# A change to a kernel

A Trainium2 kernel in Tile. Each change is traced through the code before it is run; then its result is given, and at the end why.

## The inputs

From the reference program:

~~~python
D_MODEL = 1024
BATCH = 1
SEQ = 1024
DEPTH = 1
DEC_BATCH = 1
DEC_SEQ = 64
PAST_LEN = 512
CHUNK = 64
N_META = 16
HEAD_DIM = 64
D_ATT = D_MODEL // 2
D_CONV = D_MODEL - D_ATT
N_HEADS = D_ATT // HEAD_DIM
N_KV = 2
GROUP = N_HEADS // N_KV
KV_DIM = N_KV * HEAD_DIM
WINDOW = 128
BAND_CHUNKS = -(-WINDOW // CHUNK) + 1
CONV_W = 31
RMS_EPS = 1e-6
LN_EPS = 1e-5
ATTN_SCALE = HEAD_DIM ** -0.5
SPLIT_IDX = [D_ATT, D_ATT + KV_DIM, D_ATT + 2 * KV_DIM, 2 * D_ATT + 2 * KV_DIM,
             2 * D_ATT + 2 * KV_DIM + 2 * D_CONV]
D_IN = 2 * D_ATT + 2 * KV_DIM + 3 * D_CONV
kernel_name = "hymba_swa_sink_conformer_conv_stream_step"
_drawn_inputs = setup_inputs
def setup_inputs(seed: int = 0) -> dict:
    key = jax.random.key(seed)
    ks = jax.random.split(key, 18)
    rows = min(WINDOW, PAST_LEN)
    f32 = jnp.float32
    nrm = lambda k, shp: jax.random.normal(k, shp, f32)
    return {
        "x_prompt": nrm(ks[0], (BATCH, SEQ, D_MODEL)),
        "x_sample": nrm(ks[1], (DEC_BATCH, DEC_SEQ, D_MODEL)),
        "cache_k": nrm(ks[2], (DEPTH, DEC_BATCH, rows, N_KV, HEAD_DIM)),
        "cache_v": nrm(ks[3], (DEPTH, DEC_BATCH, rows, N_KV, HEAD_DIM)),
        "state_conv": 0.5 * nrm(ks[4], (DEPTH, DEC_BATCH, CONV_W - 1, D_CONV)),
        "meta_tokens": nrm(ks[5], (N_META, D_MODEL)),
        "g_pre": 1.0 + 0.05 * nrm(ks[6], (DEPTH, D_MODEL)),
        "w_in": nrm(ks[7], (DEPTH, D_MODEL, D_IN)) * D_MODEL ** -0.5,
        "sinks": 0.5 * nrm(ks[8], (DEPTH, N_HEADS)),
        "g_att": 1.0 + 0.05 * nrm(ks[9], (DEPTH, D_ATT)),
        "conv_w": nrm(ks[10], (DEPTH, CONV_W, D_CONV)) * CONV_W ** -0.5,
        "ln_g": 1.0 + 0.05 * nrm(ks[11], (DEPTH, D_CONV)),
        "ln_b": 0.02 * nrm(ks[12], (DEPTH, D_CONV)),
        "w_pw": nrm(ks[13], (DEPTH, D_CONV, D_CONV)) * D_CONV ** -0.5,
        "g_conv": 1.0 + 0.05 * nrm(ks[14], (DEPTH, D_CONV)),
        "w_out": nrm(ks[15], (DEPTH, D_ATT + D_CONV, D_MODEL)) * (D_ATT + D_CONV) ** -0.5,
        "g_post": 1.0 + 0.05 * nrm(ks[16], (DEPTH, D_MODEL)),
    }
def setup_inputs(seed=0):
    import zlib
    import numpy as np
    out = dict(_drawn_inputs(seed))
    spreads = {}
    factors = {'sinks': 8.0, 'ln_b': 5.586}
    for name, (base, spread) in spreads.items():
        noise = np.random.default_rng([zlib.crc32(name.encode()), seed]).standard_normal(out[name].shape)
        drawn = base * np.exp(spread * noise) if base else spread * noise
        out[name] = __import__('jax').numpy.asarray(drawn.astype(out[name].dtype))
    for name, factor in factors.items():
        out[name] = (out[name] * factor).astype(out[name].dtype)
    return out
~~~

## The kernel

This version passes the check below. Lines that stand in the diff are not repeated here, as marked.

~~~python
from contextlib import ExitStack, contextmanager
import numpy as np
import concourse.bass as bass
import concourse.tile as tile
from concourse import mybir
from concourse.masks import make_identity
from concourse._compat import with_exitstack
F32 = mybir.dt.float32
F32R = mybir.dt.float32r
AF = mybir.ActivationFunctionType
ALU = mybir.AluOpType
P = 128
D = 1024
SEQ = 1024
DEC = 64
META = 16
NTOK = SEQ + DEC + META
NQ = SEQ + DEC
KT = D // P
HD = 64
NH = 8
W = 31
LEFT = W - 1
UW = LEFT + SEQ + LEFT + DEC
HW = UW - LEFT
SOFF = SEQ + LEFT
CH = ((0, 384), (384, 768), (768, NTOK))
LNC = ((0, 280), (280, 560), (560, 840), (840, HW))
NCHUNK = SEQ // HD
NKEY = 192 + META + 1
RMS_EPS = 1e-6
LN_EPS = 1e-5
QT, AT, BT, GAT, GBT = 0, 4, 8, 12, 16
KM, VM = 20, 21
@with_exitstack
def layer_kernel(ctx: ExitStack, tc: tile.TileContext, x, w_in, w_pw, w_out, vec, g_post,
                 bias_in, cache_kT, cache_k, cache_v, stateT,
                 y_p, y_s, nk_p, nv_p, nc_p, nk_s, nv_s, nc_s):
    nc = tc.nc
    @contextmanager
    def prio(p):
        old = tc.cur_priority
# ... lines 43 to 48 stand in the diff
    m4 = ctx.enter_context(tc.tile_pool(name="m4", bufs=2))
    sm = ctx.enter_context(tc.tile_pool(name="sm", bufs=2))
    psum = ctx.enter_context(tc.tile_pool(name="psum", bufs=1, space=bass.MemoryType.PSUM))
    def ps_tile(tag, bufs, name):
        return psum.tile([P, 512], F32, tag=tag, bufs=bufs, name=name)
    def chunks(ap):
        return ap.rearrange("p (c q) -> p c q", q=HD)
    def mm_ps(name):
# ... lines 57 to 62 stand in the diff
    nc.vector.memset(ones_m, 1.0 / 512.0)
    mhalf = const.tile([P, 1], F32, name="mhalf")
    nc.vector.memset(mhalf, -0.5)
    eps_ln = const.tile([P, 1], F32, name="eps_ln")
    nc.vector.memset(eps_ln, LN_EPS)
    warm = const.tile([P, 1], F32, name="warm")
    nc.scalar.activation(warm, mhalf, AF.Sigmoid)
    vt = const.tile([P, 28 + 4 * W], F32, name="vec_t")
    bias = const.tile([P, 4, NKEY], F32, name="bias")
    kw = [const.tile([P, NKEY], F32, name=f"kw{i}") for i in range(3)]
    vB = [const.tile([P, P], F32, name=f"vB{i}") for i in range(2)]
    vcache = const.tile([P, P], F32, name="vcache")
    kTb = const.tile([P, NTOK], F32, name="kTb")
    vTb = const.tile([P, NTOK], F32, name="vTb")
    qb = const.tile([P, NCHUNK + 1, 4, HD], F32, name="qb")
    H = const.tile([P, 4, HW], F32, name="H")
    sqc = const.tile([P, HW], F32, name="sqc")
    ra = const.tile([P, 9], F32, name="ra")
    rc = const.tile([P, 9], F32, name="rc")
    g_pre = vt[:, 0:8]
    g_ac = vt[:, 8:16]
    ln_g = vt[:, 16:20]
    ln_b = vt[:, 20:24]
    snk = vt[:, 24:28]
    def conv_w(i, j):
        return vt[:, 28 + i * W + j:29 + i * W + j]
    def load_w(src, name):
        raw = wp.tile([P, KT, P], F32, tag="wraw", bufs=2, name=f"wraw{name}")
        nc.sync.dma_start(raw, src.rearrange("p (k c) -> p k c", k=KT))
        hi = wp.tile([P, KT, P], F32R, tag="whi", name=f"whi{name}")
        lo = wp.tile([P, KT, P], F32R, tag="wlo", name=f"wlo{name}")
        nc.scalar.activation(hi, raw, AF.Copy)
        nc.gpsimd.tensor_tensor(out=lo, in0=raw, in1=hi.bitcast(F32), op=ALU.subtract)
        return hi, lo
    def load_in(mi):
        return load_w(w_in[mi], f"{mi}")
    def xrows(T):
        return P if T < 8 else NTOK - 8 * P
    xT = []
    xis = {}
    def load_x(T):
        r = xrows(T)
        xi = slot(("T", "P", "B")[T % 3], f"x{T}", (P, D))
        nc.sync.dma_start(xi[:r], x[T * P:T * P + r])
        xis[T] = xi
    def rstd_of(dst, ss, r, n):
        nc.vector.tensor_scalar(out=ss[:r, 0:1], in0=ss[:r, 0:1], scalar1=1.0 / n, scalar2=RMS_EPS,
                                op0=ALU.mult, op1=ALU.add)
        nc.gpsimd.tensor_tensor(out=dst[:r], in0=ss[:r, 0:1], in1=mhalf[:r], op=ALU.pow)
# ... lines 112 to 158 stand in the diff
            s, e = max(c0, a), min(c1, b)
            if s < e:
# ... lines 161 to 185 stand in the diff
        nc.sync.dma_start(nc_s[:, i * P:(i + 1) * P], so[:LEFT, P:2 * P])
    def conv(i):
        u = us[i]
        h = H[:, i, :]
        nc.vector.tensor_scalar(out=h, in0=u[:, 0:HW], scalar1=conv_w(i, 0), scalar2=None,
                                op0=ALU.mult)
# ... lines 192 to 217 stand in the diff
            nc.scalar.activation(H[:, i, a:b], H[:, i, a:b], AF.Silu, scale=ln_g[:, i:i + 1],
                                 bias=ln_b[:, i:i + 1])
    def pointwise(n, wpw):
        a, b = LNC[n]
        w = b - a
        hc = H[:, :, a:b]
        zh = slot("T", f"zh{n}", (P, 4, 280), F32R)
        zl = slot("P", f"zl{n}", (P, 4, 280), F32R)
        nc.scalar.activation(zh[:, :, :w], hc, AF.Copy)
        nc.vector.tensor_tensor(out=zl[:, :, :w], in0=hc, in1=zh[:, :, :w].bitcast(F32),
                                op=ALU.subtract)
        for m in range(4):
            hi, lo = wpw[m // 2]
            off = 4 * (m % 2)
# ... lines 232 to 238 stand in the diff
                if m == 0:
                    nc.scalar.activation(sqc[:, a:b], ps[:, :w], AF.Square)
                else:
                    t = sm.tile([P, 384], F32, tag="gate", bufs=4, name=f"csq{n}_{m}")
                    nc.scalar.activation(t[:, :w], ps[:, :w], AF.Square)
# ... lines 244 to 256 stand in the diff
        t0 = c * HD
        if sample:
            kt = kw[2]
            nc.gpsimd.tensor_copy(kt[:, P:192], kTb[:, SEQ:NQ])
# ... lines 261 to 283 stand in the diff
            for g in range(2):
                i = 2 * g + j
                nc.vector.tensor_tensor_reduce(
                    out=T[:, i, lo:], in0=sps[g][:, j * 256 + lo:j * 256 + NKEY],
                    in1=bias[:, i, lo:], scale=-0.125, scalar=3.0e38, op0=ALU.add, op1=ALU.min,
                    accum_out=st[:, i:i + 1])
                nc.scalar.activation(T[:, i, lo:], T[:, i, lo:], AF.Exp, scale=-1.0,
                                     bias=st[:, i:i + 1], accum_out=st[:, 4 + i:5 + i])
        nc.vector.reciprocal(st[:, 8:12], st[:, 4:8])
# ... lines 293 to 318 stand in the diff
        if Tt not in asq:
            asq[Tt] = sm.tile([P, 4, P], F32, tag="asq", bufs=2, name=f"asq{Tt}")
        o = (c % 2) * HD
        nc.scalar.activation(asq[Tt][:, :, o:o + HD], av4, AF.Square)
        if c % 2 or sample:
            w = HD if sample else P
# ... lines 325 to 368 stand in the diff
                                scalar2=None, op0=ALU.mult)
    nc.scalar.dma_start(kw[2][:, 0:P], cache_kT)
# ... lines 371 to 390 stand in the diff
    nc.sync.dma_start(nk_p, so[:, 0:P])
# ... lines 392 to 428 stand in the diff
    wo = {}
    order = [4, 5, 6, 7, 0, 1, 2, 3]
    for pz in range(3):
        ks = order[3 * pz:3 * pz + 3]
        bt = bigp.tile([P, len(ks), 2, D], F32R, tag=f"big{pz}", name=f"wo{pz}")
        for i, k in enumerate(ks):
            raw = wp.tile([P, KT * P], F32, tag="wraw", bufs=2, name=f"woraw{k}")
            nc.sync.dma_start(raw, w_out[k])
            hi = bt[:, i, 0, :]
            lo = bt[:, i, 1, :]
            nc.scalar.activation(hi, raw, AF.Copy, scale=g_ac[:, k:k + 1])
            nc.vector.scalar_tensor_tensor(out=lo, in0=raw, scalar=g_ac[:, k:k + 1],
                                           in1=hi.bitcast(F32), op0=ALU.mult, op1=ALU.subtract)
            wo[k] = (hi, lo)
    gp = slot("B", "gpost", (P, D))
    nc.sync.dma_start(gp, g_post.broadcast_to([P, D]))
    for T in range(9):
        r = P if T < 8 else HD
        t0 = T * P
        h0 = T * P if T < 8 else SOFF
# ... lines 449 to 455 stand in the diff
            d = mh[:, 4 * half:4 * half + 4, :r]
            dl = ml[:, 4 * half:4 * half + 4, :r]
            if half:
                src = H[:, :, h0:h0 + r]
            else:
                src = qb[:, 2 * T:2 * T + r // HD].rearrange("p c t q -> p t c q")
                d = d.rearrange("p t (c q) -> p t c q", q=HD)
                dl = dl.rearrange("p t (c q) -> p t c q", q=HD)
            nc.scalar.activation(d, src, AF.Copy)
            nc.vector.tensor_tensor(out=dl, in0=src, in1=d.bitcast(F32), op=ALU.subtract)
        xi = slot("T", f"xr{T}", (P, D))
        nc.sync.dma_start(xi[:r], x[t0:t0 + r])
        y = slot("B", f"y{T}", (P, D))
        ss = sm.tile([P, 3], F32, tag="yss", bufs=3, name=f"yss{T}")
        for j in range(2):
            for half in (1, 0):
                ps = mm_ps(f"y{T}_{j}_{half}")
# ... lines 473 to 480 stand in the diff
                        nc.scalar.activation(ys, ps[:r, :], AF.Copy, scale=rc[:r, T:T + 1])
                    else:
                        nc.vector.scalar_tensor_tensor(out=ys, in0=ps[:r, :], scalar=ra[:r, T:T + 1],
                                                       in1=ys, op0=ALU.mult, op1=ALU.add)
            nc.scalar.activation(vTb[:r, j * 512:(j + 1) * 512], ys, AF.Square, accum_out=ss[:r, j:j + 1])
            nc.vector.tensor_tensor(out=ys, in0=ys, in1=gp[:r, j * 512:(j + 1) * 512], op=ALU.mult)
        rstd_y(ss, r)
        o = slot("P", f"o{T}", (P, D))
        for j in range(2):
            js = slice(j * 512, (j + 1) * 512)
            nc.vector.scalar_tensor_tensor(out=o[:r, js], in0=y[:r, js], scalar=ss[:r, 2:3], in1=xi[:r, js],
                                           op0=ALU.mult, op1=ALU.add)
            dst = y_p[t0:t0 + r] if T < 8 else y_s
            nc.sync.dma_start(dst[:, js], o[:r, js])
_OUTS = [(1024, 1024), (64, 1024), (128, 128), (128, 128), (30, 512),
         (128, 128), (128, 128), (30, 512)]
_SHAPES = [(1, 1024, 1024), (1, 64, 1024), (1, 1, 128, 2, 64), (1, 1, 128, 2, 64),
           (1, 1, 30, 512), (1, 1, 128, 2, 64), (1, 1, 128, 2, 64), (1, 1, 30, 512)]
def _head_cols(base):
    return [np.r_[base + 64 * t:base + 64 * t + 64, base + 64 * (t + 4):base + 64 * (t + 4) + 64]
            for t in range(4)]
def _plain_cols(base, n):
    return [np.arange(base + 128 * i, base + 128 * (i + 1)) for i in range(n)]
def _layout(inputs):
    f = {k: np.asarray(v) for k, v in inputs.items()}
    x = np.concatenate([f["x_prompt"][0], f["x_sample"][0], f["meta_tokens"]], axis=0)
    w = f["w_in"][0].reshape(8, 128, -1)
    cols = (_head_cols(0) + _plain_cols(1280, 4) + _plain_cols(1792, 4) + _head_cols(768)
            + _plain_cols(2304, 4) + _plain_cols(512, 2))
    w_in = np.stack([w[:, :, c].transpose(1, 0, 2).reshape(128, 1024) for c in cols])
    hrow = np.concatenate(_head_cols(0))
    orow = np.concatenate([hrow, np.arange(512, 1024)])
    w_out = f["w_out"][0][orow].reshape(8, 128, 1024)
    pw = f["w_pw"][0].reshape(4, 128, 2, 2, 128)
    w_pw = pw.transpose(2, 1, 3, 0, 4).reshape(2, 128, 1024)
    fm = lambda a: a.reshape(-1, 128).T
    sinks = f["sinks"][0].reshape(4, 2)
    vec = np.concatenate([
        fm(f["g_pre"][0]), fm(f["g_att"][0][hrow]), fm(f["g_conv"][0]), fm(f["ln_g"][0]),
        fm(f["ln_b"][0]), np.repeat(sinks.T, 64, axis=0),
        f["conv_w"][0].reshape(31, 4, 128).transpose(2, 1, 0).reshape(128, 124)], axis=1)
    bias = np.zeros((2, 64, 4, NKEY), np.float32)
    dist = np.abs(np.arange(64)[:, None] + 128 - np.arange(192)[None, :]).astype(np.float32)
    for i in range(4):
        for h2 in range(2):
            bias[h2, :, i, :192] = -8.0 * 2.0 ** -(2 * i + h2 + 1) * dist
    st = f["state_conv"][0, 0].reshape(30, 4, 128).transpose(2, 1, 0)
    ck = f["cache_k"][0, 0].reshape(128, 128)
    cv = f["cache_v"][0, 0].reshape(128, 128)
    return [x, w_in, w_pw, w_out, vec, f["g_post"].reshape(1, 1024),
            bias.reshape(128, 4, NKEY), ck.T, ck, cv, st]
_IN_NAMES = ["x", "w_in", "w_pw", "w_out", "vec", "g_post", "bias", "cache_kT", "cache_k",
             "cache_v", "stateT"]
def kernel(**inputs):
    import concourse.bacc as _bacc
    from concourse.bass_utils import run_bass_kernel_spmd as _run
    nc = _bacc.Bacc("TRN2", target_bir_lowering=False, num_devices=1)
    arrays, args = {}, []
    for name, a in zip(_IN_NAMES, _layout(inputs)):
        a = np.ascontiguousarray(a)
        arrays[f"in_{name}_dram"] = a
        args.append(nc.dram_tensor(f"in_{name}_dram", a.shape, mybir.dt.from_np(a.dtype),
                                   kind="ExternalInput").ap())
    for i, shape in enumerate(_OUTS):
        args.append(nc.dram_tensor(f"out_{i}_dram", shape, F32, kind="ExternalOutput").ap())
    with tile.TileContext(nc) as tc:
        layer_kernel(tc, *args)
    r = _run(nc, [arrays], core_ids=[0])
    return tuple(np.asarray(r.results[0][f"out_{i}_dram"]).reshape(s) for i, s in enumerate(_SHAPES))
~~~

## The check

Each version is built for the chip and then run in the instruction-level simulator with its race detector on. The run must end, and the outputs must be finite and agree with the reference within bounds. A version can fail by a data race, a semaphore race, a deadlock, NaN or inf, wrong values, a read of memory that it has not written, or a refusal by the build. The simulator fills memory that was never written with NaN and refuses most reads of bytes that still belong to an earlier tile. Tile gives a tile its slot at its first write; tiles of one tag take their slots in the order in which the code first writes them, while other ready work may be reordered; a deadlock over slots is found when the kernel is built.

## Change 1, to the kernel above

~~~diff
--- before.py
+++ after.py
@@ -43,6 +43,10 @@
         tc.cur_priority = p
         yield
         tc.cur_priority = old
+    def mm(*a, **k):
+        return tc.keep_in_program_order(nc.tensor.matmul(*a, **k))
+    def tp(*a, **k):
+        return tc.keep_in_program_order(nc.tensor.transpose(*a, **k))
     const = ctx.enter_context(tc.tile_pool(name="const", bufs=1))
     bigp = ctx.enter_context(tc.tile_pool(name="bigp", bufs=1))
     wp = ctx.enter_context(tc.tile_pool(name="wp", bufs=2))
@@ -57,6 +61,8 @@
         return ps_tile("mm", 3, name)
     def slot(tag, name, shape=(P, 1152), dt=F32):
         return m4.tile(list(shape), dt, tag=tag, bufs=4 if tag == "B" else 2, name=name)
+    URG = -100000
+    CONV = 500000
     ident = const.tile([P, P], F32, name="ident")
     make_identity(nc, ident)
     ones_m = const.tile([P, P], F32, name="ones_m")
@@ -112,47 +118,60 @@
     def rstd_y(ss, r):
         nc.vector.tensor_tensor(out=ss[:r, 0:1], in0=ss[:r, 0:1], in1=ss[:r, 1:2], op=ALU.add)
         rstd_of(ss[:, 2:3], ss, r, D)
-    def prep_chunk(n):
+    def prep_stats(n):
         c0, c1 = CH[n]
-        xt = bigp.tile([P, KT, 2, c1 - c0], F32R, tag=f"big{n}", name=f"xT{n}")
-        xT.append(xt)
-        xns = []
+        xT.append(bigp.tile([P, KT, 2, c1 - c0], F32R, tag=f"big{n}", name=f"xT{n}"))
         for T in range(3 * n, 3 * n + 3):
             r = xrows(T)
             xi = xis[T]
             ss = sm.tile([P, 2], F32, tag="ss", bufs=3, name=f"ss{T}")
-            if T % 3 == 1:
-                nc.vector.tensor_tensor_reduce(out=kTb[:r, :D], in0=xi[:r], in1=xi[:r],
-                                               scale=1.0, scalar=0.0, op0=ALU.mult, op1=ALU.add,
-                                               accum_out=ss[:r, 0:1])
-            else:
-                nc.scalar.activation(vTb[:r, :D], xi[:r], AF.Square, accum_out=ss[:r, 0:1])
+            nc.scalar.activation(vTb[:r, :D], xi[:r], AF.Square, accum_out=ss[:r, 0:1])
             rstd_of(ss[:, 1:2], ss, r, D)
             nc.vector.tensor_scalar(out=xi[:r], in0=xi[:r], scalar1=ss[:r, 1:2], scalar2=None,
                                     op0=ALU.mult)
-            xns.append((xi, r))
-        w = c1 - c0
-        for k in range(KT):
-            ps = ps_tile("s" if k % 2 else "pt", 2, f"xps{n}_{k}")
-            for i, (xn, r) in enumerate(xns):
-                nc.tensor.transpose(ps[:, i * P:i * P + r], xn[:r, k * P:(k + 1) * P], ident[:r, :r])
-            nc.scalar.activation(xt[:, k, 0, :w], ps[:, :w], AF.Copy, scale=g_pre[:, k:k + 1])
-            nc.vector.scalar_tensor_tensor(out=xt[:, k, 1, :w], in0=ps[:, :w],
-                                           scalar=g_pre[:, k:k + 1],
-                                           in1=xt[:, k, 0, :w].bitcast(F32),
-                                           op0=ALU.mult, op1=ALU.subtract)
-    def gemm(mi, n, w):
-        hi, lo = w
+    def xps(n, k):
+        w = CH[n][1] - CH[n][0]
+        xt = xT[n]
+        ps = ps_tile("s" if k % 2 else "pt", 2, f"xps{n}_{k}")
+        for i, T in enumerate(range(3 * n, 3 * n + 3)):
+            r = xrows(T)
+            tp(ps[:, i * P:i * P + r], xis[T][:r, k * P:(k + 1) * P], ident[:r, :r])
+        nc.scalar.activation(xt[:, k, 0, :], ps[:, :w], AF.Copy, scale=g_pre[:, k:k + 1])
+        nc.vector.scalar_tensor_tensor(out=xt[:, k, 1, :], in0=ps[:, :w],
+                                       scalar=g_pre[:, k:k + 1], in1=xt[:, k, 0, :].bitcast(F32),
+                                       op0=ALU.mult, op1=ALU.subtract)
+    def unit(mi, n, w, done):
         c0, c1 = CH[n]
         if mi not in (KM, VM) and not (AT <= mi < GAT):
             c1 = min(c1, NQ)
         wd = c1 - c0
-        ps = mm_ps(f"g{mi}_{n}")
-        for k in range(KT):
-            for s, (lw, part) in enumerate(((hi, 0), (hi, 1), (lo, 0))):
-                nc.tensor.matmul(ps[:, :wd], lhsT=lw[:, k, :], rhs=xT[n][:, k, part, :wd],
-                                 start=(k == 0 and s == 0), stop=(k == KT - 1 and s == 2))
-        return ps, c0, c1
+        box = []
+        def step(k, s):
+            def go():
+                hi, lo = w()
+                if not box:
+                    box.append(mm_ps(f"g{mi}_{n}"))
+                lw, part = ((hi, 0), (hi, 1), (lo, 0))[s]
+                mm(box[0][:, :wd], lhsT=lw[:, k, :], rhs=xT[n][:, k, part, :wd],
+                   start=(k == 0 and s == 0), stop=(k == KT - 1 and s == 2))
+                if k == KT - 1 and s == 2:
+                    with prio(URG):
+                        done(box[0], n, c0, c1)
+            return go
+        return [step(k, s) for k in range(KT) for s in range(3)]
+    def lazy(mi):
+        box = []
+        def get():
+            if not box:
+                box.append(load_in(mi))
+            return box[0]
+        return get
+    queue = []
+    def fill(k):
+        for _ in range(min(k, len(queue))):
+            queue.pop(0)()
+    def drain():
+        fill(len(queue))
     def ucols(c0, c1):
         out = []
         for a, b, off in ((0, SEQ, LEFT), (SEQ, NQ, 2 * LEFT), (NQ, NTOK, LEFT - NTOK)):
@@ -161,25 +180,36 @@
                 out.append((s, e, s + off))
         return out
     us = {}
-    def glu(i, n, wa, wb):
-        if n == 0:
+    def ab_units(i):
+        wa, wb = lazy(AT + i), lazy(BT + i)
+        out = []
+        pas = {}
+        def start():
             us[i] = u = slot("B", f"u{i}")
             nc.vector.memset(u[:, 0:LEFT - META], 0.0)
             nc.sync.dma_start(u[:, LEFT + SEQ:LEFT + SEQ + LEFT], stateT[:, i, :])
-        u = us[i]
-        pa, c0, c1 = gemm(AT + i, n, wa)
-        pb, _, _ = gemm(BT + i, n, wb)
-        with prio(URG):
+        def done_a(ps, n, c0, c1):
+            pas[n] = ps
+        def done_b(pb, n, c0, c1):
+            if n == 0:
+                start()
+            u = us[i]
             sg = sm.tile([P, 384], F32, tag="gate", bufs=4, name=f"sg{i}_{n}")
             nc.scalar.activation(sg[:, :c1 - c0], pb[:, :c1 - c0], AF.Sigmoid)
             for s, e, o in ucols(c0, c1):
-                nc.vector.tensor_tensor(out=u[:, o:o + e - s], in0=pa[:, s - c0:e - c0],
+                nc.vector.tensor_tensor(out=u[:, o:o + e - s], in0=pas[n][:, s - c0:e - c0],
                                         in1=sg[:, s - c0:e - c0], op=ALU.mult)
+            if n == 2:
+                with prio(CONV + 1000 * i):
+                    conv(i)
+        for n in range(3):
+            out.append((unit(AT + i, n, wa, done_a), unit(BT + i, n, wb, done_b)))
+        return out
     def conv_outs(i):
         u = us[i]
         ps = ps_tile("pt", 2, f"uo{i}")
-        nc.tensor.transpose(ps[:LEFT, 0:P], u[:, SEQ:SEQ + LEFT], ident)
-        nc.tensor.transpose(ps[:LEFT, P:2 * P], u[:, UW - LEFT:UW], ident)
+        tp(ps[:LEFT, 0:P], u[:, SEQ:SEQ + LEFT], ident)
+        tp(ps[:LEFT, P:2 * P], u[:, UW - LEFT:UW], ident)
         so = sm.tile([P, 2 * P], F32, tag="gate", bufs=4, name=f"uso{i}")
         nc.scalar.activation(so[:LEFT], ps[:LEFT, :2 * P], AF.Copy)
         nc.sync.dma_start(nc_p[:, i * P:(i + 1) * P], so[:LEFT, 0:P])
@@ -192,26 +222,32 @@
         for j in range(1, W):
             nc.vector.scalar_tensor_tensor(out=h, in0=u[:, j:j + HW], scalar=conv_w(i, j), in1=h,
                                            op0=ALU.mult, op1=ALU.add)
-    def ln(n):
+    lnt = {}
+    def ln_mean(n):
         a, b = LNC[n]
         w = b - a
         hc = H[:, :, a:b]
-        def bc(ap):
-            return ap.unsqueeze(1).broadcast_to([P, 4, w])
-        sq = slot("T", f"lnsq{n}", (P, 4, 280))
+        sq = lnt[n] = slot("B", f"lnsq{n}", (P, 4, 280))
         nc.gpsimd.tensor_tensor(out=sq[:, 0:2, :w], in0=hc[:, 0:2], in1=hc[:, 2:4], op=ALU.add)
         nc.gpsimd.tensor_tensor(out=sq[:, 2, :w], in0=sq[:, 0, :w], in1=sq[:, 1, :w], op=ALU.add)
-        mu = ps_tile("av", 1, f"mu{n}")
-        nc.tensor.matmul(mu[:, :w], lhsT=ones_m, rhs=sq[:, 2, :w], start=True, stop=True)
-        nc.vector.tensor_tensor(out=hc, in0=hc, in1=bc(mu[:, :w]), op=ALU.subtract)
+        mu = ps_tile("pt", 2, f"mu{n}")
+        mm(mu[:, :w], lhsT=ones_m, rhs=sq[:, 2, :w], start=True, stop=True)
+        nc.vector.tensor_tensor(out=hc, in0=hc, in1=mu[:, :w].unsqueeze(1).broadcast_to([P, 4, w]),
+                                op=ALU.subtract)
         nc.scalar.activation(sq[:, :, :w], hc, AF.Square)
         nc.gpsimd.tensor_tensor(out=sq[:, 0:2, :w], in0=sq[:, 0:2, :w], in1=sq[:, 2:4, :w], op=ALU.add)
         nc.gpsimd.tensor_tensor(out=sq[:, 2, :w], in0=sq[:, 0, :w], in1=sq[:, 1, :w], op=ALU.add)
-        var = ps_tile("av", 1, f"var{n}")
-        nc.tensor.matmul(var[:, :w], lhsT=ones_m, rhs=sq[:, 2, :w], start=True, stop=True)
+    def ln_var(n):
+        a, b = LNC[n]
+        w = b - a
+        hc = H[:, :, a:b]
+        sq = lnt[n]
+        var = ps_tile("pt", 2, f"var{n}")
+        mm(var[:, :w], lhsT=ones_m, rhs=sq[:, 2, :w], start=True, stop=True)
         nc.scalar.activation(sq[:, 0, :w], var[:, :w], AF.Sqrt, bias=eps_ln)
         nc.vector.reciprocal(sq[:, 1, :w], sq[:, 0, :w])
-        nc.vector.tensor_tensor(out=hc, in0=hc, in1=bc(sq[:, 1, :w]), op=ALU.mult)
+        nc.vector.tensor_tensor(out=hc, in0=hc, in1=sq[:, 1, :w].unsqueeze(1).broadcast_to([P, 4, w]),
+                                op=ALU.mult)
     def ln_silu(n):
         a, b = LNC[n]
         for i in range(4):
@@ -232,7 +268,7 @@
             ps = mm_ps(f"pw{n}_{m}")
             for k in range(4):
                 for s, (lw, z) in enumerate(((hi, zh), (hi, zl), (lo, zh))):
-                    nc.tensor.matmul(ps[:, :w], lhsT=lw[:, off + k, :], rhs=z[:, k, :w],
+                    mm(ps[:, :w], lhsT=lw[:, off + k, :], rhs=z[:, k, :w],
                                      start=(k == 0 and s == 0), stop=(k == 3 and s == 2))
             with prio(URG):
                 nc.vector.tensor_copy(H[:, m, a:b], ps[:, :w])
@@ -244,13 +280,15 @@
                     nc.gpsimd.tensor_tensor(out=sqc[:, a:b], in0=sqc[:, a:b], in1=t[:, :w], op=ALU.add)
     def row_rstd(src, r, dst, name):
         ps = ps_tile("av", 1, name)
-        nc.tensor.matmul(ps[:r, 0:2], lhsT=src, rhs=ones_m[:, 0:2], start=True, stop=True)
+        mm(ps[:r, 0:2], lhsT=src, rhs=ones_m[:, 0:2], start=True, stop=True)
         t = sm.tile([P, 1], F32, tag="rr", bufs=2, name=name + "t")
         nc.vector.tensor_scalar(out=t[:r], in0=ps[:r, 0:1], scalar1=RMS_EPS, scalar2=None,
                                 op0=ALU.add)
         nc.gpsimd.tensor_tensor(out=dst[:r], in0=t[:r], in1=mhalf[:r], op=ALU.pow)
     asq = {}
-    def att_chunk(c):
+    kb = HD + META
+    att = {}
+    def att_scores(c):
         sample = c == NCHUNK
         lo = 0 if sample else max(0, P - HD * c)
         ka = P - lo
@@ -261,23 +299,12 @@
         else:
             kt = kw[c % 2]
             nc.gpsimd.tensor_copy(kt[:, lo:192], kTb[:, t0 - P + lo:t0 + HD])
-        vps = ps_tile("pt", 2, f"vps{c}")
-        vb = vB[c % 2]
-        if sample:
-            va = vcache
-        elif ka:
-            nc.tensor.transpose(vps[:ka, P:2 * P], vTb[:, t0 - P + lo:t0], ident)
-            va = sm.tile([P, P], F32, tag="va", bufs=2, name=f"va{c}")
-        nc.tensor.transpose(vps[:HD, 0:P], vTb[:, t0:t0 + HD], ident)
-        nc.scalar.activation(vb[:HD], vps[:HD, 0:P], AF.Copy)
-        if ka and not sample:
-            nc.scalar.activation(va[:ka], vps[:ka, P:2 * P], AF.Copy)
         sps = [ps_tile("s", 2, f"s{c}_{g}") for g in range(2)]
         for j in range(2):
             for g in range(2):
-                nc.tensor.matmul(sps[g][:, j * 256 + lo:j * 256 + NKEY],
-                                 lhsT=qb[g * HD:(g + 1) * HD, c, 2 * j:2 * j + 2, :],
-                                 rhs=kt[g * HD:(g + 1) * HD, lo:NKEY], start=True, stop=True)
+                mm(sps[g][:, j * 256 + lo:j * 256 + NKEY],
+                   lhsT=qb[g * HD:(g + 1) * HD, c, 2 * j:2 * j + 2, :],
+                   rhs=kt[g * HD:(g + 1) * HD, lo:NKEY], start=True, stop=True)
         T = slot("T", f"T{c}", (P, 4, NKEY))
         st = sm.tile([P, 12], F32, tag="st", bufs=2, name=f"st{c}")
         for j in range(2):
@@ -293,26 +320,43 @@
         for i in range(4):
             nc.vector.tensor_scalar(out=T[:, i, lo:], in0=T[:, i, lo:], scalar1=st[:, 8 + i:9 + i],
                                     scalar2=None, op0=ALU.mult)
+        att[c] = (sample, lo, ka, t0, T)
+    def att_transpose(c):
+        sample, lo, ka, t0, T = att[c]
         pt = slot("P", f"PT{c}", (P, 2, 512))
         if ka:
             pa = ps_tile("pt", 2, f"pa{c}")
             for i in range(4):
-                nc.tensor.transpose(pa[:ka, i * P:(i + 1) * P], T[:, i, lo:P], ident)
+                tp(pa[:ka, i * P:(i + 1) * P], T[:, i, lo:P], ident)
             nc.scalar.activation(pt[:ka, 0, :], pa[:ka, :], AF.Copy)
         pb = ps_tile("pt", 2, f"pb{c}")
-        kb = HD + META
         for i in range(4):
-            nc.tensor.transpose(pb[:kb, i * P:(i + 1) * P], T[:, i, P:P + kb], ident)
+            tp(pb[:kb, i * P:(i + 1) * P], T[:, i, P:P + kb], ident)
         nc.vector.tensor_copy(pt[:kb, 1, :], pb[:kb, :])
+        vps = ps_tile("av", 1, f"vps{c}")
+        vb = vB[c % 2]
+        va = None
+        if sample:
+            va = vcache
+        elif ka:
+            tp(vps[:ka, P:2 * P], vTb[:, t0 - P + lo:t0], ident)
+            va = sm.tile([P, P], F32, tag="va", bufs=2, name=f"va{c}")
+        tp(vps[:HD, 0:P], vTb[:, t0:t0 + HD], ident)
+        nc.scalar.activation(vb[:HD], vps[:HD, 0:P], AF.Copy)
+        if ka and not sample:
+            nc.scalar.activation(va[:ka], vps[:ka, P:2 * P], AF.Copy)
+        att[c] += (pt, va, vb)
+    def att_values(c):
+        sample, lo, ka, t0, T, pt, va, vb = att[c]
         av = ps_tile("av", 1, f"av{c}")
         for part in range(2):
             for g in range(2):
                 if part == 0 and ka:
-                    nc.tensor.matmul(av[g * HD:(g + 1) * HD, :256], lhsT=va[:ka, g * HD:(g + 1) * HD],
-                                     rhs=pt[:ka, 0, g * 256:(g + 1) * 256], start=True, stop=False)
+                    mm(av[g * HD:(g + 1) * HD, :256], lhsT=va[:ka, g * HD:(g + 1) * HD],
+                       rhs=pt[:ka, 0, g * 256:(g + 1) * 256], start=True, stop=False)
                 if part == 1:
-                    nc.tensor.matmul(av[g * HD:(g + 1) * HD, :256], lhsT=vb[:kb, g * HD:(g + 1) * HD],
-                                     rhs=pt[:kb, 1, g * 256:(g + 1) * 256], start=(ka == 0), stop=True)
+                    mm(av[g * HD:(g + 1) * HD, :256], lhsT=vb[:kb, g * HD:(g + 1) * HD],
+                       rhs=pt[:kb, 1, g * 256:(g + 1) * 256], start=(ka == 0), stop=True)
         av4 = av[:, :256].rearrange("p (t q) -> p t q", t=4)
         nc.scalar.activation(qb[:, c], av4, AF.Copy)
         Tt = c // 2
@@ -325,44 +369,33 @@
             s = asq[Tt]
             nc.gpsimd.tensor_tensor(out=s[:, 0:2, :w], in0=s[:, 0:2, :w], in1=s[:, 2:4, :w], op=ALU.add)
             nc.gpsimd.tensor_tensor(out=s[:, 0, :w], in0=s[:, 0, :w], in1=s[:, 1, :w], op=ALU.add)
-            row_rstd(s[:, 0, :w], w, ra[:, Tt:Tt + 1], f"ra{Tt}")
-    URG = -100000
+    def att_stats(Tt):
+        w = HD if Tt == 8 else P
+        row_rstd(asq[Tt][:, 0, :w], w, ra[:, Tt:Tt + 1], f"ra{Tt}")
     nc.scalar.dma_start(vt, vec)
-    wa = load_in(AT)
     for T in range(3):
         load_x(T)
-    wb = load_in(BT)
-    prep_chunk(0)
+    ab = ab_units(0)
+    prep_stats(0)
     for T in range(3, 6):
         load_x(T)
-    prep_chunk(1)
-    glu(0, 0, wa, wb)
+    for k in range(KT):
+        xps(0, k)
+    prep_stats(1)
     for T in range(6, 9):
         load_x(T)
-    prep_chunk(2)
-    glu(0, 1, wa, wb)
-    glu(0, 2, wa, wb)
-    conv_outs(0)
-    conv(0)
-    def do_ab(i):
-        wa, wb = load_in(AT + i), load_in(BT + i)
-        for n in range(3):
-            glu(i, n, wa, wb)
-        conv_outs(i)
-        conv(i)
-    def do_kv(mi, dst):
-        w = load_in(mi)
-        for n in range(3):
-            ps, c0, c1 = gemm(mi, n, w)
-            with prio(URG):
-                nc.scalar.activation(dst[:, c0:c1], ps[:, :c1 - c0], AF.Copy)
-    def do_q(t):
-        w = load_in(QT + t)
-        for n in range(3):
-            ps, c0, c1 = gemm(QT + t, n, w)
-            with prio(URG):
-                nc.scalar.activation(qb[:, c0 // HD:c1 // HD, t, :], chunks(ps[:, :c1 - c0]), AF.Copy)
-    do_ab(1)
+    for n in range(3):
+        ua, ub = ab[n]
+        queue.extend(ua + ub)
+        if n == 1:
+            prep_stats(2)
+        if n < 2:
+            fill(36)
+            for k in range(KT):
+                xps(n + 1, k)
+                if k % 2:
+                    fill(3)
+        drain()
     nc.scalar.dma_start(bias, bias_in)
     for t in range(4):
         nc.vector.tensor_scalar(out=bias[:, t, NKEY - 1:NKEY], in0=snk[:, t:t + 1], scalar1=8.0,
@@ -371,20 +404,60 @@
     nc.scalar.dma_start(vcache, cache_v)
     nc.scalar.dma_start(nk_s[0:64], cache_k[64:128])
     nc.scalar.dma_start(nv_s[0:64], cache_v[64:128])
-    do_kv(KM, kTb)
-    do_kv(VM, vTb)
+    def add_ab(i):
+        for ua, ub in ab_units(i):
+            queue.extend(ua + ub)
+    def add_kv(mi, dst):
+        w = lazy(mi)
+        for n in range(3):
+            queue.extend(unit(mi, n, w, lambda ps, n, c0, c1: nc.scalar.activation(
+                dst[:, c0:c1], ps[:, :c1 - c0], AF.Copy)))
+    def add_q(t):
+        w = lazy(QT + t)
+        for n in range(3):
+            queue.extend(unit(QT + t, n, w, lambda ps, n, c0, c1: nc.scalar.activation(
+                qb[:, c0 // HD:c1 // HD, t, :], chunks(ps[:, :c1 - c0]), AF.Copy)))
+    gbs = {}
+    def add_gb(t):
+        w = lazy(GBT + t)
+        def done(ps, n, c0, c1):
+            if n == 0:
+                gbs[t] = slot("B", f"gb{t}")
+            nc.scalar.activation(gbs[t][:, c0:c1], ps[:, :c1 - c0], AF.Copy)
+        for n in range(3):
+            queue.extend(unit(GBT + t, n, w, done))
+    def add_ga(t):
+        w = lazy(GAT + t)
+        def done(ps, n, c0, c1):
+            gt = sm.tile([P, 384], F32, tag="gate", bufs=4, name=f"ga{t}_{n}")
+            nc.scalar.activation(gt[:, :c1 - c0], ps[:, :c1 - c0], AF.Silu)
+            dst = qb[:, c0 // HD:c1 // HD, t, :]
+            nc.gpsimd.tensor_tensor(out=dst, in0=dst, in1=chunks(gt[:, :c1 - c0]), op=ALU.mult)
+        for n in range(3):
+            queue.extend(unit(GAT + t, n, w, done))
+    add_ab(1)
+    fill(12)
+    conv_outs(0)
+    drain()
+    add_kv(KM, kTb)
+    fill(12)
+    conv_outs(1)
+    add_kv(VM, vTb)
+    drain()
+    add_q(0)
+    fill(12)
     for i in range(3):
         nc.gpsimd.tensor_copy(kw[i][:, 192:208], kTb[:, NQ:NTOK])
         nc.gpsimd.memset(kw[i][:, 208:209], 0.0)
     mps = ps_tile("pt", 2, "mps")
-    nc.tensor.transpose(mps[:META, :P], vTb[:, NQ:NTOK], ident)
+    tp(mps[:META, :P], vTb[:, NQ:NTOK], ident)
     for i in range(2):
         nc.scalar.activation(vB[i][64:64 + META], mps[:META, :P], AF.Copy)
     ops_ = ps_tile("pt", 2, "ops")
-    nc.tensor.transpose(ops_[:, 0:P], kTb[:, SEQ - P:SEQ], ident)
-    nc.tensor.transpose(ops_[:, P:2 * P], vTb[:, SEQ - P:SEQ], ident)
-    nc.tensor.transpose(ops_[:HD, 2 * P:3 * P], kTb[:, SEQ:NQ], ident)
-    nc.tensor.transpose(ops_[:HD, 3 * P:4 * P], vTb[:, SEQ:NQ], ident)
+    tp(ops_[:, 0:P], kTb[:, SEQ - P:SEQ], ident)
+    tp(ops_[:, P:2 * P], vTb[:, SEQ - P:SEQ], ident)
+    tp(ops_[:HD, 2 * P:3 * P], kTb[:, SEQ:NQ], ident)
+    tp(ops_[:HD, 3 * P:4 * P], vTb[:, SEQ:NQ], ident)
     so = slot("P", "kvo", (P, 512))
     nc.scalar.activation(so[:, 0:256], ops_[:, 0:256], AF.Copy)
     nc.scalar.activation(so[:HD, 256:512], ops_[:HD, 256:512], AF.Copy)
@@ -392,37 +465,50 @@
     nc.sync.dma_start(nv_p, so[:, P:2 * P])
     nc.sync.dma_start(nk_s[64:128], so[:HD, 2 * P:3 * P])
     nc.sync.dma_start(nv_s[64:128], so[:HD, 3 * P:4 * P])
+    add_q(1)
+    add_ab(2)
+    drain()
+    add_q(2)
+    fill(12)
+    conv_outs(2)
+    add_q(3)
+    drain()
+    add_ab(3)
     for t in range(4):
-        do_q(t)
-    att_chunk(NCHUNK)
-    for c in range(NCHUNK):
-        att_chunk(c)
-    do_ab(2)
-    do_ab(3)
+        add_gb(t)
+    order = [NCHUNK] + list(range(NCHUNK))
+    n3 = 6 * 24
+    for i in range(len(order) + 1):
+        if i < len(order):
+            att_scores(order[i])
+        fill(8)
+        if i:
+            att_transpose(order[i - 1])
+        fill(8)
+        if i:
+            att_values(order[i - 1])
+        fill(4)
+        if i >= 2:
+            c = order[i - 2]
+            if c % 2 or c == NCHUNK:
+                att_stats(c // 2)
+        fill(6)
+        if i == 7:
+            conv_outs(3)
+    drain()
+    att_stats(7)
+    for t in range(4):
+        add_ga(t)
     for n in range(4):
-        ln(n)
-    gbs = []
-    for t in range(4):
-        w = load_in(GBT + t)
-        gt = slot("B", f"gb{t}")
-        gbs.append(gt)
-        for n in range(3):
-            ps, c0, c1 = gemm(GBT + t, n, w)
-            with prio(URG):
-                nc.scalar.activation(gt[:, c0:c1], ps[:, :c1 - c0], AF.Copy)
+        fill(24)
+        ln_mean(n)
+        fill(24)
+        ln_var(n)
+    drain()
     for n in range(4):
         ln_silu(n)
     for t in range(4):
         nc.scalar.activation(gbs[t][:, :NQ], gbs[t][:, :NQ], AF.Silu)
-    for t in range(4):
-        w = load_in(GAT + t)
-        for n in range(3):
-            ps, c0, c1 = gemm(GAT + t, n, w)
-            with prio(URG):
-                gt = sm.tile([P, 384], F32, tag="gate", bufs=4, name=f"ga{t}_{n}")
-                nc.scalar.activation(gt[:, :c1 - c0], ps[:, :c1 - c0], AF.Silu)
-            dst = qb[:, c0 // HD:c1 // HD, t, :]
-            nc.gpsimd.tensor_tensor(out=dst, in0=dst, in1=chunks(gt[:, :c1 - c0]), op=ALU.mult)
     wpw = [load_w(w_pw[mp], f"pw{mp}") for mp in range(2)]
     for n in range(4):
         pointwise(n, wpw)
@@ -449,7 +535,6 @@
         for t in range(4):
             dst = H[:, t, h0:h0 + r]
             nc.gpsimd.tensor_tensor(out=dst, in0=dst, in1=gbs[t][:, t0:t0 + r], op=ALU.mult)
-        row_rstd(sqc[:, h0:h0 + r], r, rc[:, T:T + 1], f"rc{T}")
         mh = wp.tile([P, KT, P], F32R, tag="whi", name=f"mh{T}")
         ml = wp.tile([P, KT, P], F32R, tag="wlo", name=f"ml{T}")
         for half in range(2):
@@ -473,8 +558,13 @@
                 for k in range(4 * half, 4 * half + 4):
                     hi, lo = wo[k]
                     for s, (lw, rh) in enumerate(((mh, hi), (ml, hi), (mh, lo))):
-                        nc.tensor.matmul(ps[:r, :], lhsT=lw[:, k, :r], rhs=rh[:, j * 512:(j + 1) * 512],
+                        mm(ps[:r, :], lhsT=lw[:, k, :r], rhs=rh[:, j * 512:(j + 1) * 512],
                                          start=(k == 4 * half and s == 0), stop=(k == 4 * half + 3 and s == 2))
+                if T == 0 and j == 0 and half == 1 or j == 1 and half == 0 and T < 8:
+                    Tn = T + j
+                    rn = P if Tn < 8 else HD
+                    hn = Tn * P if Tn < 8 else SOFF
+                    row_rstd(sqc[:, hn:hn + rn], rn, rc[:, Tn:Tn + 1], f"rc{Tn}")
                 ys = y[:r, j * 512:(j + 1) * 512]
                 with prio(URG):
                     if half == 1:
~~~

### Trace

1. Hunks in order.
- `mm` and `tp` wrap each matmul and transpose in `tc.keep_in_program_order`.
- `URG` moves up and `CONV` is new.
- `prep_chunk` becomes `prep_stats` plus `xps`, touching tags ss, s, pt, big{n} and `vTb`.
- `gemm` becomes `unit`, giving 24 queued steps on PSUM tag mm. `lazy`, `queue`, `fill` and `drain` are new.
- `glu` becomes `ab_units`: tag B for `u`, tag gate for `sg`, with `conv(i)` called inside `done_b`.
- `ln` becomes `ln_mean` and `ln_var`. Its scratch moves from tag T to tag B, and its PSUM from av to pt.
- `pointwise` and `row_rstd` change only to `mm`.
- `att_chunk` becomes `att_scores`, `att_transpose`, `att_values` and `att_stats`. `vps` moves from pt to av.
- The driver is rebuilt around the queue, with gb units inside the attention loop and ga units before and among ln.
- The final loop moves `row_rstd(sqc...)` to after a matmul group.

2. x tiles. Does any load wait on a transpose placed later on the ordered PE queue? T holds x0 and x3, P holds x1 and x4, B holds x2 and x5. `load_x(6)` follows all of `xps(0, k)`, so x0 is released by transposes that need only x0 to x2. x6 to x8 then feed `prep_stats(2)` at n=1 and `xps(2, k)` after it. For n=2, columns 768 to 1104 give w=336, made of 128+128+80; `ps[:, :w]` is fully written. No blockage here.

3. Units. `fill(36)` at n=0 runs 24 a steps and 12 b steps. `xps(1, k)` follows, with 3 steps after each odd k: 4*3=12, which finishes b. mm has three banks. pa0 and pb0 are read by `done_b`, and pa1 takes the third. `done_a` keeps pa until its b arrives, so at most two or three are live. `hi, lo = w()` loads on first use, AT then BT, two buffers each in whi and wlo. No step uses a pair after two newer loads. `dst` in `add_kv` is a function argument, so each lambda keeps its own.

4. `ab_units`: `start()` creates u{i} before the n=0 products. `ucols` covers prompt, sample and meta: the meta tokens land at 1088+30-1104=14, so 14..30; memset covers 0..14, stateT 1054..1084, sample 1084..1148. All of u is written. `conv(i)` runs after n=2 in trace order. `conv_outs(0)` is called after that, and `conv_outs(1)` after the drain of add_ab(1). `conv_outs(2)` follows a drain too. `conv_outs(3)` comes at i=7, after 8*26=208 steps, and u3 is complete at 144.

5. Attention. Slots T: `att_scores(order[i])` writes T while T of order[i-1] is still live, which makes two of two. The next one waits for the transposes of order[i-1], already earlier on PE. PT has two buffers and its reader is in the same trip. `vps` and `av` alternate on the single av bank; `vps` is evacuated by ScalarE before `av` needs it, with no PE work between that depends on `av`. `va` has two buffers. `vB` rows 64:80 come from `mps`, and rows :64 from each trip, so `vb[:kb]` with kb=80 is written.

6. asq: order is 16, 0, 1, ..., 15. asq[8] is created at i=1, asq[0] at i=2, and asq[1] at i=4. `att_stats(8)` runs at i=2, so its slot is free by then. `att_stats(0)` runs at i=4 for order[2]=1. At i=17, order[15]=14 is even and gives nothing; `att_stats(7)` follows the loop. Every ra column is made.

7. Moved `row_rstd`: the condition parses as (T==0, j==0, half==1) or (j==1, half==0, T<8). Column 0 is issued before its first read by `rc[:r, T:T + 1]`, and columns 1 to 8 are made in trips 0 to 7. The indices hold.

8. Tag B, four slots. First writes in code order: x2, x5, x8, u0, u1, u2, u3, gb0, gb1, gb2, gb3, then whatever `ln_mean` takes. gb positions: the queue at loop start holds 6*24=144 steps for ab3 and 4*72=288 for gb, 432 in all. The loop runs 18 trips of 8+8+4+6=26, that is 468. gb0 is first written at step 168 (i=6), gb3 at step 144+216+24=384 (i=14). Each takes a slot left by u0 to u3, whose readers are conv and conv_outs, already traced. So all four gb tiles are written before `ln_mean(0)`.

9. Then `sq = lnt[n] = slot("B", f"lnsq{n}", ...)` needs a slot. Which B tile can be released first? u0 to u3 have already handed theirs over to gb0 to gb3. Each gb tile is still to be read by `nc.scalar.activation(gbs[t][:, :NQ], gbs[t][:, :NQ], AF.Silu)` and, in all nine final trips, by `nc.gpsimd.tensor_tensor(out=dst, in0=dst, in1=gbs[t][:, t0:t0 + r], op=ALU.mult)`.

10. Does that last multiply depend on ln? `dst = H[:, t, h0:h0 + r]`, and H there is what `pointwise` copied from PSUM, from `zh` made of H after `ln_silu`, after `ln_var`, after `ln_mean`, whose first instruction writes `sq`. The cycle is lnsq0 -> slot of a gb -> final multiply -> pointwise -> ln -> lnsq0.

11. Does the starting kernel hold five B tiles as well, which would show this count to be wrong? `gp = slot("B", "gpost", ...)` also follows four live gb tiles. But the final multiplies read only H and gb and need neither `gp` nor `y`, so all nine trips of them can be issued ahead, and gb is then released. The old ln scratch was in tag T, outside B. The counts agree; only the new lnsq placement closes a loop.

12. Could lnsq0 slip in before gb3? Tags are first written in code order, so no. Even if it did, `mu` is a matmul held in program order behind gb3's matmuls, and behind ga matmuls that need mm banks; gb3's evacuation would wait for a slot that lnsq0 holds at least until `mu` runs.

13. PSUM pt for mu and var: two banks, earlier users pa, pb and uo already evacuated. Operands there are legal; GpSimd touches only SBUF `sq` and `hc`.

14. Weighing: races, unwritten reads and indices closed at the places traced. The B tag needs five slots live at once, with the fifth required before any of the four can be freed. This holds on every schedule, and slot deadlocks are found while building, so it is met before any value is computed. The forecast is a deadlock at lnsq0.

Verdict before the run: it deadlocks (chance of passing: 3 in 100).

### Result

The version deadlocked.

~~~text
DeadlockException: Deadlock detected!
Tile lnsq0_2951 (needed by I-2952, InstTensorTensor from kernel.py::231) is waiting for a slot of tag 'B' of pool 'm4' (bufs=4); all of that tag's slots are held by gb0_2035, gb1_2266, gb2_2483, gb3_2721.
Tile whi14_3141 (needed by I-3143, InstActivation from kernel.py::100) is waiting for a slot of tag 'whi' of pool 'wp' (bufs=2); all of that tag's slots are held by whi12_2919, whi13_3032.
Tile wrawpw0_3353 (needed by I-3354, InstDMACopy from kernel.py::97) is waiting for a slot of tag 'wraw' of pool 'wp' (bufs=2); all of that tag's slots are held by wraw14_3139, wraw15_3243.
If the tiles on a line above must be live at the same time, raise bufs= for their tag or give some of them another tag.
  line 636, in kernel: with tile.TileContext(nc) as tc:
~~~

## Trying a fix

Steps 8 to 10 found it: `lnsq0_2951` asks tag B for a fifth slot while gb0 to gb3 hold all four (bufs=4). The whi14 and wrawpw0 lines follow from `mu` blocking the matrix queue. The scratch needs slots whose holders finish before ln; tag T offers two.

~~~diff
--- before.py
+++ after.py
@@ -228,5 +228,5 @@
         w = b - a
         hc = H[:, :, a:b]
-        sq = lnt[n] = slot("B", f"lnsq{n}", (P, 4, 280))
+        sq = lnt[n] = slot("T", f"lnsq{n}", (P, 4, 280))
         nc.gpsimd.tensor_tensor(out=sq[:, 0:2, :w], in0=hc[:, 0:2], in1=hc[:, 2:4], op=ALU.add)
         nc.gpsimd.tensor_tensor(out=sq[:, 2, :w], in0=sq[:, 0, :w], in1=sq[:, 1, :w], op=ALU.add)
~~~

The last attention T tiles are released by transposes issued before `ln_mean(0)`, and lnsq2 waits only for lnsq0, whose `var` matmul precedes `mu` of chunk 2. zh0 follows after `ln_var`. The row of 1120 floats is as long as that of `zh`, already in tag T, so space does not grow. The remaining risk is a second fault in the queue driver, hidden because the build stopped here; the traced counts make that less likely than a pass. Chance of passing: 84 in 100.

The patched version passed the check.

The pass confirms that moving the scratch out of tag B removes the deadlock, and that the queue driver hid no second fault that this check finds; the patched version was not run on a chip. The patch cures the fault for the check and keeps the rest of the change. It puts the scratch back in tag T, where the kernel before the change had it. That tag has two buffers, so lnsq2 must wait for an earlier scratch tile, as the try says of lnsq0. A fifth B buffer is another place, if space allows; no run tried it.

## Why change 1 failed

The case turns on the slot rule in the check's text: a tile gets its slot at its first write, and tiles of one tag are first written in code order. A scratch tile whose result the holders' last readers need can therefore never take a slot from them. Before the change two things kept these lines safe: the scratch was in tag T, and the gb tiles were first written after the `ln` loop.

On a chip. The build stops while the instructions are being ordered, so no program exists and nothing reaches a chip.

The trace in hindsight. The forecast of a deadlock was right. Steps 8 to 10 decided it and hold: the counts are 144+24 for gb0 and 144+216+24 for gb3, at 26 steps a trip, and step 10 closed the cycle through H. The holders that the message names agree with step 12, that lnsq0 cannot come before gb3. The patched version differs only in the tag, so the doubts about PSUM, `asq`, `row_rstd` and `ucols` are settled for this check. Step 11's account of how `gp` gets its slot fits that pass, though no printed schedule shows the order.

To carry over. When a change moves long-lived tiles earlier, or moves scratch into their tag, count the tiles live at the new first write against bufs. If they fill it, check whether the last readers of all the holders depend on the newcomer; one holder whose readers do not can still hand over its slot.
